# A change to a kernel

A Trainium2 kernel in Tile. Each change is traced through the code before it is run; then its result is given, and at the end why.

## The inputs

From the reference program:

~~~python
D_MODEL = 1024
BATCH = 1
SEQ = 512
DEPTH = 2
HEAD_DIM = 64
ROT_DIM = HEAD_DIM // 4
ROPE_THETA = 500000.0
A_HEADS = (D_MODEL // 2) // (2 * HEAD_DIM)
B_HEADS = (D_MODEL // 2) // HEAD_DIM
KV_LORA = D_MODEL // 4
IDX_HEADS = 4
IDX_DIM = 64
TOPK_MAX = 256
QBLOCK = 128
C_WIDTH = D_MODEL // 2
CONV_W = 3
POOL_WINDOWS = (2, 4, 8, 16)
POOL_WIDTH = D_MODEL // 2
POOL_GROUP = POOL_WIDTH // len(POOL_WINDOWS)
MEM_LEN = 256
X_HEADS = 4
X_HEAD_DIM = D_MODEL // 8
D_FF = 4 * D_MODEL
EPS = 1e-6
N_EVEN = (DEPTH + 1) // 2
N_ODD = DEPTH // 2
EVEN_SPLITS = (A_HEADS * 2 * HEAD_DIM, A_HEADS * 2 * HEAD_DIM, A_HEADS * 2 * HEAD_DIM,
               B_HEADS * HEAD_DIM, KV_LORA, IDX_HEADS * IDX_DIM, IDX_DIM, IDX_HEADS)
EVEN_IN = sum(EVEN_SPLITS)
ODD_SPLITS = (C_WIDTH, C_WIDTH, C_WIDTH, POOL_WIDTH)
ODD_IN = sum(ODD_SPLITS)
DEPTH_2 = 1
MIX_WIDTH = D_MODEL
MLSTM_WIDTH = MIX_WIDTH // 2
ATTN_WIDTH = MIX_WIDTH - MLSTM_WIDTH
MLSTM_HEADS = 4
MLSTM_QKV_BLOCK = 4
def setup_inputs(seed=0):
    out = dict(first_inputs(seed))
    for name, value in second_inputs(seed + 1).items():
        if name != "x":
            out[name + "_2"] = value
    return out
def setup_inputs(seed=0):
    import zlib
    import numpy as np
    out = dict(_drawn_inputs(seed))
    spreads = {}
    factors = {'g_xattn': 8.0,
     'g_mem': 5.953,
     'gq_x': 8.0,
     'gk_x': 8.0,
     'g_kv_b': 5.274,
     'gq_b': 8.0,
     'gk_b': 7.635,
     'g_kidx': 3.253,
     'pool_scale': 3.425,
     'b_ada_2': 6.75,
     'norm1_g_2': 8.0,
     'conv_b_2': 8.0,
     'b_igate_2': 171.256,
     'b_fgate_2': 3.873,
     'mlstm_norm_g_2': 64.0,
     'mlstm_skip_2': 8.0,
     'q_norm_g_2': 8.0,
     'k_norm_g_2': 8.0,
     'rel_bias_2': 8.0,
     'norm2_g_2': 8.0,
     'b_router_2': 22.88}
    for name, (base, spread) in spreads.items():
        noise = np.random.default_rng([zlib.crc32(name.encode()), seed]).standard_normal(out[name].shape)
        drawn = base * np.exp(spread * noise) if base else spread * noise
        out[name] = jnp.asarray(drawn.astype(out[name].dtype))
    for name, factor in factors.items():
        out[name] = (out[name] * factor).astype(out[name].dtype)
    return out
~~~

## The kernel

This version passes the check below. Parts that the changes do not touch are left out, as marked.

~~~python
# ... lines 1 to 6 stand in the diff
from concourse import mybir
from concourse._compat import with_exitstack
F32 = mybir.dt.float32
F32R = mybir.dt.float32r
BF16 = mybir.dt.bfloat16
I32 = mybir.dt.int32
AF = mybir.ActivationFunctionType
OP = mybir.AluOpType
# ... lines 15 to 17 left out
D = 1024
S = 512
KT = D // 128
TT = S // 128
EPS = 1e-6
# ... lines 23 to 25 left out
COLS = (("g_mix", 16), ("g_xattn", 16), ("g_mem", 16), ("g_mlp", 16), ("norm1_g_2", 8), ("norm2_g_2", 8),
# ... lines 27 to 33 left out
def offsets(table):
    o, d = 0, {}
    for nm, n in table:
        d[nm] = (o, n)
# ... lines 38 to 40 left out
ROW, NROW = offsets(ROWS)
class Net:
# ... lines 43 to 53 left out
    def later(self, n, fn):
        self.due.append((self.now + n, fn))
    def tick(self):
        self.now += 1
        while True:
            for j, (t, fn) in enumerate(self.due):
                if t <= self.now:
                    del self.due[j]
                    fn()
                    break
            else:
                return
    def drain(self):
        while self.due:
            self.tick()
    def weave(self, main, *others):
        for _ in main:
            for g in others:
                next(g, None)
            self.tick()
    def evac(self, dst, src, scale=None):
        nc = self.nc
        self.flip ^= 1
        if self.flip:
            if scale is None:
                nc.vector.tensor_copy(dst, src)
            else:
                nc.vector.tensor_scalar(dst, src, scale, None, op0=OP.mult)
        else:
            nc.scalar.activation(dst, src, AF.Copy, scale=1.0 if scale is None else scale)
    def split(self, hi, lo, src, scale=None, eng=None):
        nc = self.nc
        eng = eng or nc.vector
        nc.scalar.activation(hi, src, AF.Copy, scale=1.0 if scale is None else scale)
        h = hi.bitcast(F32)
        if scale is None:
            eng.tensor_tensor(lo, src, h, op=OP.subtract)
        else:
            eng.scalar_tensor_tensor(lo, src, scale, h, op0=OP.mult, op1=OP.subtract)
    def mm3(self, ps, lh, ll, rh, rl, start, stop):
        mm = self.nc.tensor.matmul
        mm(ps, lh, rh, start=start, stop=False)
        mm(ps, lh, rl, start=False, stop=False)
        mm(ps, ll, rh, start=False, stop=stop)
    def bank(self, shape, name):
        return self.ps.tile(shape, F32, tag="mm", name=name, bufs=6)
    def small(self, shape, tag, bufs=None):
        return self.sm.tile(shape, F32, tag=tag, name=tag, bufs=bufs)
    def wload(self, ap, kt, c):
        nc = self.nc
        raw = self.wp.tile([128, kt, c], F32, tag="wr", name="wr", bufs=3)
        o = 0
        for w in ap:
            n = w.shape[1]
            nc.sync.dma_start(raw[:, :, o:o + n], w.rearrange("(k p) c -> p k c", p=128))
            o += n
        hi = self.wp.tile([128, kt, c], F32R, tag="wh", name="wh", bufs=4)
        lo = self.wp.tile([128, kt, c], F32R, tag="wl", name="wl", bufs=4)
        self.wflip ^= 1
        self.split(hi, lo, raw, eng=nc.gpsimd if self.lo_pool and self.wflip else nc.vector)
        return hi, lo
    def log_exp(self):
# ... lines 116 to 125 stand in the diff
        nc.vector.tensor_tensor(t, v, r, op=OP.mult)
        nc.vector.scalar_tensor_tensor(t, t, -0.5, r, op0=OP.mult, op1=OP.mult)
        nc.vector.scalar_tensor_tensor(r, t, 1.5, r, op0=OP.add, op1=OP.mult)
# ... lines 129 to 135 stand in the diff
              for k in range(0, kt, half)]
        for g in range(0, tiles, group):
            ps = {i: self.bank([128, n], "mm_tok") for i in range(g, min(g + group, tiles))}
            for c, (wh, wl) in enumerate(ws):
                for i, p in ps.items():
                    o = slice(i * 128, (i + 1) * 128)
                    for j in range(min(half, kt - c * half)):
                        k = c * half + j
# ... lines 144 to 150 stand in the diff
        for c in range(0, m, per):
            g = min(per, m - c)
            wh, wl = self.wload([w[:, c * 128:(c + g) * 128]], kt, g * 128)
            for j in range(g):
                ps = self.bank([128, n], "mm_feat")
                s = slice(j * 128, (j + 1) * 128)
                for k in order:
                    self.mm3(ps, wh[:, k, s], wl[:, k, s], xh[:, k], xl[:, k], k == order[0], k == order[-1])
                yield c + j, ps
    def transposes(self, blocks, p=128):
        pt = self.ps.tile([128, 4, 128], F32, tag="tp", name="tp")
# ... lines 162 to 176 stand in the diff
            if step:
                step(k)
            self.square(ss, src[:, k], k, even)
        return ss
    def square(self, ss, src, k, even=False):
        nc = self.nc
        if k == 0:
            nc.scalar.activation(ss, src, AF.Square)
        else:
            sq = self.wk.tile(list(ss.shape), F32, tag="sq", name="sq")
            nc.scalar.activation(sq, src, AF.Square)
            (nc.vector if k == KT - 1 or even and k % 2 else nc.gpsimd).tensor_tensor(ss, ss, sq, op=OP.add)
    def norm(self, gcol, row=False, src=None, n=S, xh=None, xl=None, even=False):
        src = self.xT if src is None else src
        if xh is None:
# ... lines 192 to 200 stand in the diff
        for t in range(nt):
# ... lines 202 to 216 stand in the diff
        self.cp = cp = pool("const", bufs=1)
        self.res = pool("res", bufs=1)
        self.sm = pool("small", bufs=3)
        self.ps = pool("ps", bufs=2, space=PSUM)
        self.xs = pool("xs", bufs=1, side="right")
        self.dense = ctx.enter_context(ExitStack())
        self.wk = self.dense.enter_context(tc.tile_pool(name="work", bufs=2, side="right"))
        self.wts()
        self.kvs = ctx.enter_context(ExitStack())
        self.xT = self.res.tile([128, KT, S], F32, name="xT")
        self.par = cp.tile([128, NCOL], F32, name="par")
        nc.scalar.dma_start(self.par, a["par"])
        for k in range(0, KT, 2):
            nc.sync.dma_start(self.xT[:, k:k + 2], a["xT"][k * 128:(k + 2) * 128].rearrange("(k p) s -> p k s", p=128))
        self.ident = cp.tile([128, 128], F32, name="ident")
        nc.scalar.dma_start(self.ident, a["c_ident"])
        self.row = cp.tile([128, NROW], F32, name="row")
        nc.scalar.dma_start(self.row, a["row"].to_broadcast([128, NROW]))
        self.ones = cp.tile([128, 128], F32, name="ones")
        nc.vector.memset(self.ones, 1.0)
        self.identb = cp.tile([128, 128], BF16, name="identb")
        nc.vector.tensor_copy(self.identb, self.ident)
        caus = cp.tile([128, 128], F32, name="causf")
        nc.gpsimd.memset(caus, 0.0)
        nc.gpsimd.affine_select(out=caus, in_=caus, pattern=[[-1, 128]], compare_op=OP.is_ge, fill=NEG,
# ... lines 242 to 247 left out
        for nm, sc in (("gq_a", 0.125), ("gq_b", 0.125), ("q_norm_g_2", 0.125), ("gq_x", 128 ** -0.5),
                       ("g_sub_a", 0.8)):
            g = self.g(nm)
# ... lines 251 to 253 left out
        self.wp = self.dense_w.enter_context(self.tc.tile_pool(name="wts", bufs=3, side="right"))
    def g(self, nm, i=0, n=None):
        r, m = COL[nm]
        n = m if n is None else n
        return self.par[:, r + i * n:r + (i + 1) * n]
    def r(self, nm):
        o, n = ROW[nm]
        return self.row[:, o:o + n]
    def add_x(self, m, ps):
        self.nc.vector.tensor_tensor(self.xT[:, m], self.xT[:, m], ps, op=OP.add)
# ... lines 264 to 305 left out
        if nm in ROW:
# ... lines 307 to 312 left out
    def rope(self, x, nh, c, s, i, vec=False):
        eng = self.nc.vector if vec else self.nc.gpsimd
# ... lines 315 to 321 left out
    def head_norm(self, dst, ps, nh, e, rs, vec=False):
        nc = self.nc
        sq = self.wk.tile([128, nh * e], F32, tag="sq", name="sq")
        sc = 1.0 if rs is None else rs
        nc.scalar.activation(sq, ps, AF.Square, scale=sc)
        if not vec:
            nc.scalar.activation(dst.rearrange("p h e -> p (h e)"), ps, AF.Copy, scale=sc)
        ss = self.small([128, nh], "hn_s")
        nc.vector.tensor_reduce(ss, sq.rearrange("p (h e) -> p h e", h=nh), axis=AX.X, op=OP.add)
        nc.vector.tensor_scalar(ss, ss, 1.0 / e, EPS, op0=OP.mult, op1=OP.add)
        r = self.rsqrt(ss, nh, rs if vec else None)
        src = ps.rearrange("p (h e) -> p h e", h=nh) if vec else dst
        (nc.vector if vec else nc.gpsimd).tensor_tensor(dst, src, r[:, :, None].to_broadcast([128, nh, e]), op=OP.mult)
    def scores(self, qT, kT, n, mask=None, mask_at=0):
        nc = self.nc
        ps = self.bank([128, n], "at_s")
        nc.tensor.matmul(ps, qT, kT, start=True, stop=True)
        if mask is not None:
            nc.tensor.matmul(ps[:, mask_at:], self.identb, mask, start=False, stop=True, skip_group_check=True)
        return ps
    def exp_rows(self, ps, n, sums):
        nc = self.nc
        mx = self.small([128, 1], "sx_m", 6)
        nc.vector.tensor_reduce(mx, ps, axis=AX.X, op=OP.max, negate=True)
        p = self.at.tile([128, n], F32, tag="p", name="p", bufs=8)
        nc.scalar.activation(p, ps, AF.Exp, bias=mx, accum_out=sums)
        return p
    def rows_T(self, p, nk):
        pt = self.transposes([p[:, k * 128:(k + 1) * 128] for k in range(nk)])
        PT = self.at.tile([128, 4, 128], F32, tag="pt", name="pt", bufs=3)
        self.evac(PT[:, 0:nk], pt[:, 0:nk])
        return PT
    def even_mixer(self):
        nc, a = self.nc, self.a
        with ExitStack() as c:
            pool = lambda name, **k: c.enter_context(self.tc.tile_pool(name=name, **k))
# ... lines 358 to 364 stand in the diff
                self.log_exp()
                tab = {nm: self.rope_gain(mp, nm, sin, cos)
                       for nm in ("gq_a", "gk_a", "gq_b", "gk_b", "g_kidx", "one")}
                lv = tp.tile([128, 4, 64], F32, name="lv")
                nc.scalar.dma_start(lv.rearrange("p j e -> p (j e)"), a["lam"].to_broadcast([128, 256]))
# ... lines 370 to 372 left out
                nc.scalar.activation(ls, ls, AF.Exp)
                nc.vector.tensor_scalar(nlam, ls[:, 1:2], ls[:, 0:1], -0.2, op0=OP.subtract, op1=OP.add)
            self.at = pool("mix0a", bufs=2)
# ... lines 376 to 380 left out
            def ckv(i, ps):
                o = slice(i * 128, (i + 1) * 128)
                ck = mp.tile([128, 2, 128], F32, tag="ck", name="ck", bufs=2)
                kk = mp.tile([128, 2, 64], F32, tag="kk", name="kk", bufs=2)
                ss = self.small([128, 2], "hn_s")
                sq = self.wk.tile([128, 320], F32, tag="sq", name="sq")
                nc.scalar.activation(sq[:, 0:256], ps[:, 0:256], AF.Square, scale=rc[:, 0, i:i + 1],
                                     accum_out=ss[:, 0:1])
                nc.scalar.activation(sq[:, 256:], ps[:, 256:320], AF.Square, scale=rc[:, 1, i:i + 1],
                                     accum_out=ss[:, 1:2])
                nc.vector.tensor_scalar(ss, ss, EPS, None, op0=OP.add)
                r = self.rsqrt(ss, 2, rs[:, i:i + 1])
                nc.scalar.activation(ck.rearrange("p j c -> p (j c)"), ps[:, 0:256], AF.Copy, scale=r[:, 0:1])
                nc.scalar.activation(kk[:, 0], ps[:, 256:320], AF.Copy, scale=r[:, 1:2])
                self.rope(kk[:, 0:1], 1, *tab["g_kidx"], i)
                nc.gpsimd.tensor_copy(kk[:, 1:2], kk[:, 0:1])
                def turn():
                    pt = self.transposes([ck[:, 0], ck[:, 1], kk.rearrange("p h e -> p (h e)")])
                    for j in range(2):
                        self.split(ckT[0][:, j, o], ckT[1][:, j, o], pt[:, j], self.g("g_kv_b")[:, j:j + 1])
                    self.evac(kiT[:, o], pt[:, 2], self.g("g_kidx"))
                self.later(2, turn)
            def qi(i, ps):
                q4 = mp.tile([128, 4, 64], F32, tag="ck", name="q4", bufs=2)
                nc.scalar.activation(q4.rearrange("p h e -> p (h e)"), ps[:, 0:256], AF.Copy, scale=rs[:, i:i + 1])
                nc.vector.tensor_scalar(wi[:, i], ps[:, 256:260], rs[:, i:i + 1], 0.0625, op0=OP.mult, op1=OP.mult)
                self.rope(q4, 4, *tab["one"], i)
                def turn():
                    pt = self.transposes([q4[:, 2 * j:2 * j + 2].rearrange("p h e -> p (h e)") for j in range(2)])
# ... lines 410 to 418 stand in the diff
                yield
                isc = [None]
                for i in range(1, TT):
                    n = (i + 1) * 128
                    acc = mp.tile([128, n], F32, name=f"isc{i}")
                    for h in range(4):
                        b = slice(64 * (h % 2), 64 * (h % 2) + 64)
                        ps = self.scores(qiT[b, h // 2, i * 128:n], kiT[b, 0:n], n)
                        r = self.at.tile([128, n], F32, tag="p", name="relu", bufs=8)
# ... lines 428 to 432 left out
                    nc.gpsimd.affine_select(out=acc[:, i * 128:], in_=acc[:, i * 128:], pattern=[[-1, 128]],
                                            compare_op=OP.is_ge, fill=NEG, base=0, channel_multiplier=1)
                    isc.append(acc)
                    yield
                for i in range(1, TT):
                    acc = isc[i]
                    for n in range(16):
# ... lines 440 to 442 left out
                        if n % 2:
                            yield
# ... lines 445 to 447 left out
            def heads(dst, nm, rs_on):
                def done(i, ps):
                    vec = i % 2 == 0
                    t = self.wk.tile([128, 8, 64], F32, tag="hd", name="hd", bufs=4)
                    self.head_norm(t, ps, 8, 64, rs[:, i:i + 1] if rs_on else None, vec)
                    self.rope(t, 8, *tab[nm], i, vec)
                    def turn():
                        pt = self.transposes([t[:, 2 * j:2 * j + 2].rearrange("p h e -> p (h e)") for j in range(4)])
                        self.evac(dst[:, :, i * 128:(i + 1) * 128], pt, self.g(nm))
                    self.later(2, turn)
                return done
            def values(dst, rs_on):
                return lambda i, ps: self.evac(dst[:, i], ps, rs[:, i:i + 1] if rs_on else None)
# ... lines 461 to 476 left out
            def attn_a():
                def norm_a(h, po, r0):
                    oa = self.wk.tile([128, TT, 128], F32, tag="hd", name="oa", bufs=4)
                    nc.scalar.activation(oa, po, AF.Copy)
                    f = self.small([128, TT], "a_v")
                    sq = self.wk.tile([128, TT, 128], F32, tag="sq", name="sq")
# ... lines 483 to 490 left out
                    def turn():
# ... lines 492 to 524 left out
            def attn_b():
                qbT = self.qbT
                for hp in range(4):
                    po = self.bank([128, S], "mm_o")
                    for i in range(TT):
                        n = (i + 1) * 128
                        P = []
# ... lines 532 to 538 left out
            def mix_b(hp, i, po, P):
                n = (i + 1) * 128
                PT = []
                for m, (p, sums) in enumerate(P):
                    rr = self.small([128, 1], "b_r")
                    nc.vector.reciprocal(rr, sums)
                    if m:
                        nc.scalar.activation(p, p, AF.Copy, scale=rr)
# ... lines 547 to 549 left out
                def out():
                    for k in range(i + 1):
                        for m in range(2):
                            e = (2 * hp + m) * 64
                            nc.tensor.matmul(po[64 * m:64 * m + 64, i * 128:n], vb[:, k, e:e + 64], PT[m][:, k],
                                             start=k == 0, stop=k == i, skip_group_check=True)
                    if i == TT - 1:
                        self.split(yh[:, 4 + hp], yl[:, 4 + hp], po)
                self.later(1, out)
            self.weave(proj_a(), steps)
            pb = proj_b()
            aa = attn_a()
            yh = self.xs.tile([128, KT, S], F32R, tag="xh", name="yh")
            yl = self.xs.tile([128, KT, S], F32R, tag="xl", name="yl")
            for j, _ in enumerate(pb):
                next(steps, None)
                if j < 8 or j % 2:
                    next(aa, None)
                self.tick()
            self.weave(aa, steps)
            for _ in steps:
                pass
            fill = iter(())
            if "xa0" in self.stages:
                fill = self.mem_kv(0, mp, ("qaT", "kaT", "va"))
            self.weave(attn_b(), fill)
            for _ in fill:
                self.tick()
            self.drain()
            for m, ps in self.proj_feat(yh, yl, a["w_out_e"][0], KT):
                self.add_x(m, ps)
    def mem_kv(self, l, pool, tags):
        nc, a = self.nc, self.a
        kvp = self.kvs.enter_context(self.tc.tile_pool(name=f"kv{l}", bufs=1, side="right"))
        kT = kvp.tile([128, 4, 256], F32, name=f"kx{l}")
        v = kvp.tile([128, 2, 512], F32, name=f"vx{l}")
        self.kv[l] = kT, v
        memT = pool.tile([128, KT, 256], F32, tag=tags[0], name="memT")
# ... lines 588 to 605 stand in the diff
            pool = lambda name, **k: c.enter_context(self.tc.tile_pool(name=name, **k))
            mp = pool(f"xa{l}", bufs=1)
            self.at = pool(f"xa{l}a", bufs=2)
            tags = ("memT", "mh", "ml")
            if l not in self.kv:
                for _ in self.mem_kv(l, mp, tags):
                    self.tick()
            kT, v = self.kv[l]
# ... lines 614 to 623 stand in the diff
                for hp in range(2):
                    ps = self.bank([128, 2, 256], "at_x")
                    for m in range(2):
                        nc.tensor.matmul(ps[:, m], qT[:, 2 * hp + m, o], kT[:, 2 * hp + m], start=True, stop=True)
                    mx = self.small([128, 2], "sx_m", 6)
                    nc.vector.tensor_reduce(mx, ps, axis=AX.X, op=OP.max, negate=True)
                    p = self.at.tile([128, 2, 256], F32, tag="p", name="p", bufs=4)
                    sums = self.small([128, 2], "a_s", 4)
                    for m in range(2):
                        nc.scalar.activation(p[:, m], ps[:, m], AF.Exp, bias=mx[:, m:m + 1],
# ... lines 634 to 638 left out
                    def turn(p=p, hp=hp):
                        PT = self.rows_T(p.rearrange("p m k -> p (m k)"), 4)
                        def out():
                            for m in range(2):
                                e = (2 * hp + m) * 128
                                for k in range(2):
                                    nc.tensor.matmul(po[:, 2 * hp + m], v[:, k, e:e + 128], PT[:, 2 * m + k],
# ... lines 646 to 670 stand in the diff
        nc, a = self.nc, self.a
        G = 4
        with self.tc.tile_pool(name=f"mlp{l}", bufs=2) as hp, ExitStack() as c:
            self.lo_pool = False
# ... lines 675 to 692 stand in the diff
                pass
            self.lo_pool = True
    def odd_mixer(self):
        nc, a = self.nc, self.a
        with self.tc.tile_pool(name="mix1", bufs=2) as mp:
            cnt = mp.tile([128, 4, 16], F32, name="cnt", bufs=1)
# ... lines 699 to 705 stand in the diff
            def one(c):
                (_, ps), = self.proj_feat(xh, xl, w[:, c * 128:(c + 1) * 128], 1)
                return ps
            for g in range(4):
# ... lines 710 to 716 stand in the diff
                    nc.gpsimd.memset(t[:, 0:step], 0.0)
                    nc.gpsimd.tensor_tensor(t[:, step:], s[:, step:], s[:, :16 + S - step], op=OP.add)
                    s, step = t, step * 2
                p = mp.tile([128, S], F32, tag="g1", name="pooled")
                nc.vector.scalar_tensor_tensor(p, s[:, 16:], 1.0 / win, z[:, 16:], op0=OP.mult, op1=OP.subtract)
                nc.vector.tensor_tensor(p[:, 0:16], s[:, 16:32], cnt[:, g], op=OP.mult)
                nc.vector.tensor_tensor(p[:, 0:16], p[:, 0:16], z[:, 16:32], op=OP.subtract)
                def pooled(g=g, p=p):
                    ps = self.bank([128, S], "mm_p")
                    nc.tensor.matmul(ps, wpool[:, g], p, start=True, stop=True)
                    self.split(yh[:, 4 + g], yl[:, 4 + g], ps, self.g("pool_scale")[:, g:g + 1])
                self.later(2, pooled)
                self.tick()
            cw = self.g("conv_w")
            for c in range(4):
                g1 = mp.tile([128, S], F32, tag="g1", name="g1")
                nc.vector.tensor_tensor(g1, one(4 + c), rb, op=OP.mult)
                self.tick()
                g2 = mp.tile([128, S], F32, tag="g2", name="g2")
                nc.vector.tensor_tensor(g2, one(8 + c), rb, op=OP.mult)
# ... lines 737 to 743 left out
                nc.gpsimd.tensor_tensor(g2, g2, rb, op=OP.mult)
                nc.vector.tensor_tensor(g2, g2, one(c), op=OP.mult)
                self.split(yh[:, c], yl[:, c], g2)
            self.drain()
            for m, ps in self.proj_feat(yh, yl, a["w_out_o"][0], KT):
                self.add_x(m, ps)
    def modulation(self, mp):
# ... lines 751 to 753 left out
        nc.scalar.activation(cT, self.g("c_2"), AF.Exp, scale=-1.0)
# ... lines 755 to 757 left out
        for g in range(3):
            ps = self.bank([128, 512], "mm_ada")
            for k in range(KT):
# ... lines 761 to 766 left out
                yield
            row = mp.tile([1, 2048], F32, tag="mrow", name="mrow")
            for q in range(4):
                self.evac(row[:, q * 512:(q + 1) * 512], ps[32 * q:32 * q + 1])
            yield
            pm = self.ps.tile([128, 16], F32, tag="tp", name="tp_m")
            for j in range(16):
                nc.tensor.matmul(pm[:, j:j + 1], row[:, j * 128:(j + 1) * 128], self.ones[0:1, 0:1],
                                 start=True, stop=True, skip_group_check=True)
            o = slice(16 * g, 16 * g + 16)
            nc.vector.tensor_tensor(mod[:, o], pm, self.g("b_ada_2")[:, o], op=OP.add)
    def norm_mod(self, gcol, i):
        nc = self.nc
# ... lines 780 to 787 stand in the diff
            t = self.wk.tile([128, S], F32, tag="sq", name="nm")
            nc.scalar.activation(t, self.xT[:, k], AF.Copy, scale=gs[:, k:k + 1])
            (nc.gpsimd if k % 2 else nc.vector).tensor_tensor(t, t, rb, op=OP.mult)
            nc.scalar.activation(xh[:, k], t, AF.Identity, bias=sh[:, k:k + 1])
            nc.vector.scalar_tensor_tensor(xl[:, k], t, sh[:, k:k + 1], xh[:, k].bitcast(F32),
                                           op0=OP.add, op1=OP.subtract)
        return xh, xl
    def mixer2(self):
        nc, a, tc = self.nc, self.a, self.tc
        self.log_exp()
        if self.mod is None:
            with tc.tile_pool(name="mod", bufs=1) as p:
                for _ in self.modulation(p):
                    pass
        with ExitStack() as c:
# ... lines 803 to 806 left out
            with tc.tile_pool(name="bias", bufs=1) as bp:
# ... lines 808 to 813 left out
                for j in range(2):
                    ps = self.bank([8, 512], "mm_b")
                    nc.tensor.matmul(ps, rel, hot[:, j * 512:(j + 1) * 512], start=True, stop=True)
                    self.evac(tb[:, j * 512:(j + 1) * 512], ps)
# ... lines 818 to 821 left out
            xh, xl = self.norm_mod(self.g("norm1_g_2"), 0)
# ... lines 823 to 829 left out
            def part(off, nh, first):
                def done(i, ps):
                    o = slice(i * 128, (i + 1) * 128)
                    if off:
                        pg = ps[:, 0:16].rearrange("p (d g h) -> p d g h", d=2, g=2)
                        dg = gt[:, i].rearrange("p (d g h) -> p d g h", d=2, g=2)
# ... lines 836 to 838 left out
                    if nh:
                        t = self.wk.tile([128, nh, 64], F32, tag="hd", name="hd", bufs=4)
                        self.head_norm(t, ps[:, off:off + nh * 64], nh, 64, None)
                        def turn():
# ... lines 843 to 876 left out
            self.drain()
            self.dense_w.close()
            yh = self.y = self.xs.tile([128, KT, S], F32R, tag="xh", name="yh"), \
                self.xs.tile([128, KT, S], F32R, tag="xl", name="yl")
            self.at = c2.enter_context(tc.tile_pool(name="mix2a", bufs=2))
# ... lines 882 to 888 left out
            self.drain()
# ... lines 890 to 895 left out
            self.drain()
# ... lines 897 to 904 left out
    def proj_late(self, xh, xl, w, m, early, late, group=4):
        ps, ws = {}, {}
# ... lines 907 to 920 left out
    def mlstm(self, mp, lp, gt, xm, og):
        nc, a = self.nc, self.a
        E = lp.tile([128, 3, 4, 4], F32, name="E")
        for j, nm in enumerate(("w_q_blk_2", "w_k_blk_2", "w_v_blk_2")):
# ... lines 925 to 930 left out
        for d in range(2):
            s = 1 if d == 0 else -1
            for dst, keep, fill in ((tri, 1.0, 0.0), (negm, 0.0, NEG)):
                nc.gpsimd.memset(dst[:, d], keep)
                nc.gpsimd.affine_select(out=dst[:, d], in_=dst[:, d], pattern=[[s, 128]], compare_op=OP.is_ge,
                                        fill=fill, base=0, channel_multiplier=-s)
# ... lines 937 to 947 left out
        nc.scalar.activation(e, e, AF.Exp, scale=-1.0)
        nc.scalar.activation(ln, e, AF.Ln, bias=1.0)
# ... lines 950 to 967 left out
            t = self.wk.tile([128, S], F32, tag="hd", name="cv", bufs=4)
# ... lines 969 to 995 left out
        for d in range(2):
            conv(1 + d)
            pb = self.bank([4, S], "mm_rb")
# ... lines 999 to 1004 left out
            for n in range(TT):
# ... lines 1006 to 1008 left out
                src = pa[:, o][:, rev]
                dst = mr[:, d, o][:, rev]
# ... lines 1011 to 1036 left out
        yh, yl = self.y
        def head(h):
            nm = lp.tile([128, 2, S], F32, tag="nm", name="nmr", bufs=2)
# ... lines 1040 to 1050 left out
        ready = head(0)
        yield False
        for h in range(4):
            nm, q, k = ready
            P = mp.tile([128, 4, 640], F32, tag="P", name="P")
            hm = lp.tile([128, TT, 128], F32, tag="hm", name="hm")
            ss = self.sm.tile([128, TT], F32, tag="ml_s", name="ml_s")
            def blocks(j, h=h, nm=nm, q=q, k=k, P=P):
                ps = self.bank([128, S], "at_g")
                nc.tensor.matmul(ps, k[:, j * 128:(j + 1) * 128], q, start=True, stop=True)
                for d in range(2):
                    for t in (range(j + 1) if d else range(j, TT)):
                        x = nm[:, d, t * 128:(t + 1) * 128]
                        b = t if d else t + 1
                        dst = P[:, j, b * 128:(b + 1) * 128]
# ... lines 1066 to 1075 left out
            def read(t, h=h, P=P, hm=hm, ss=ss):
# ... lines 1077 to 1090 left out
                sq = lp.tile([128, 128], F32, tag="zd", name="sqh", bufs=2)
                nc.scalar.activation(sq, hm[:, t], AF.Square, accum_out=ss[:, t:t + 1])
            def finish(h=h, hm=hm, ss=ss):
# ... lines 1094 to 1097 left out
                def turn():
                    pt = self.transposes([hm[:, t] for t in range(TT)])
                    y = self.wk.tile([128, S], F32, tag="hd", name="ym", bufs=4)
# ... lines 1101 to 1109 left out
            if h < 3:
                ready = head(h + 1)
# ... lines 1112 to 1117 left out
    def dilated(self, qT, kT, v, tbd):
        nc, at = self.nc, self.at
        yh, yl = self.y
        d = tbd[:]
        tr = {}
        for hp in range(4):
            for m in range(2):
                tr[hp, m] = at.tile([128, 896], F32, tag="tr", name="tr", bufs=4)
# ... lines 1126 to 1141 left out
            for i in range(TT):
# ... lines 1143 to 1147 left out
                for m in range(2):
# ... lines 1149 to 1152 left out
                    nc.vector.tensor_tensor_reduce(p[m], ps, tr[hp, m][:, s], 1.0, -3e38, OP.add, OP.max, mx[:, m:m + 1])
                nc.vector.tensor_scalar(mx, mx, -1.0, None, op0=OP.mult)
                for m in range(2):
                    nc.scalar.activation(p[m], p[m], AF.Exp, bias=mx[:, m:m + 1], accum_out=sums[:, m:m + 1])
# ... lines 1157 to 1159 left out
                nc.scalar.activation(p[1], p[1], AF.Copy, scale=rr[:, 1:2])
                self.later(3, lambda u=(hp, i, p, po): turns(*u))
                yield
    def moe(self):
        nc, a, tc, ctx = self.nc, self.a, self.tc, self.ctx
        E, CAP, NW = 16, 64, (11, 1, 3)
        if self.mod is None:
            with tc.tile_pool(name="mod", bufs=1) as p:
                for _ in self.modulation(p):
                    pass
# ... lines 1170 to 1175 left out
        wr = mo.tile([128, KT, E], F32, name="wr_r")
# ... lines 1177 to 1181 left out
        pb = self.bank([128, KT * E], "mm_rb")
        nc.tensor.matmul(pb, self.ones, wr.rearrange("p k e -> p (k e)"), start=True, stop=True)
        bias = mo.tile([128, E], F32, name="rbias")
        nc.vector.tensor_reduce(bias, pb.rearrange("p (k e) -> p e k", k=KT), axis=AX.X, op=OP.add)
# ... lines 1186 to 1189 left out
        yield
        pl = self.bank([128, S], "mm_r")
        ss = self.wk.tile([128, S], F32, tag="ss", name="ss", bufs=1)
        for k in range(KT):
            self.square(ss, self.xT[:, k], k)
            yield
        for k in range(KT):
# ... lines 1197 to 1203 stand in the diff
        early = ctx.enter_context(ExitStack())
        wpool.append(early.enter_context(tc.tile_pool(name="expwc", bufs=NW[2], side="right")))
        raw = ep.tile([128, S], F32, tag="hid", name="lraw")
        nc.vector.tensor_copy(raw, pl)
# ... lines 1208 to 1210 left out
        nc.vector.tensor_tensor(lg, lg, rs[:, :, None].to_broadcast([128, TT, E]), op=OP.mult)
# ... lines 1212 to 1215 left out
        nc.scalar.activation(lg, lg, AF.Exp)
# ... lines 1217 to 1220 left out
        pt = self.bank([E, S], "mm_a")
        for t in range(TT):
            nc.tensor.transpose(pt[:, t * 128:(t + 1) * 128], aff[:, t], self.ident)
# ... lines 1224 to 1226 left out
        for _ in range(CAP // 8):
# ... lines 1228 to 1233 left out
        pt = self.bank([128, TT, E], "mm_k")
        for t in range(TT):
            nc.tensor.transpose(pt[:, t], q[:, t * 128:(t + 1) * 128], self.ident[:E, :E])
        qt = mo.tile([128, TT, E], F32, name="qt")
        nc.vector.tensor_copy(qt, pt)
        hh = self.xs.tile([128, TT, D], F32R, tag="xh", name="hh2")
        hl = self.xs.tile([128, TT, D], F32R, tag="xl", name="hl2")
        for t in range(TT):
            for k in range(0, KT, 4):
                pt = self.transposes([self.xT[:, k + j, t * 128:(t + 1) * 128] for j in range(4)])
                pt = pt.rearrange("p j c -> p (j c)")
                raw = ep.tile([128, 512], F32, tag="hid", name="raw")
                o = slice(k * 128, (k + 4) * 128)
# ... lines 1247 to 1286 left out
        def block(b, pool):
            nonlocal xg, G, parts
            xg = pool.tile([128, KT, 256], F32, tag="xg", name="xg", bufs=1)
            G = ep.tile([128, TT, 4, CAP], F32R, tag="G", name="G")
# ... lines 1291 to 1293 left out
        for e in range(E):
# ... lines 1295 to 1299 left out
            for f in range(0, 2048, 1024):
# ... lines 1301 to 1313 left out
                for i in range(2):
                    hid = ep.tile([128, 512], F32, tag="hid", name="hid")
# ... lines 1316 to 1329 left out
            cols = [slice(0, D)] if e < E - 1 else [slice(0, 512), slice(512, 768), slice(768, D)]
            for c in cols:
# ... lines 1332 to 1344 left out
                yh = ep2.tile([128, n], F32R, tag="yh", name="yeh")
                yl = ep2.tile([128, n], F32R, tag="yl", name="yel")
# ... lines 1347 to 1364 left out
def bucket_table():
    half, exact = 16, 8
# ... lines 1367 to 1390 left out
    for nm, n in COLS:
# ... lines 1392 to 1402 left out
    out.update((nm, f(nm)) for nm in (*inputs, *CONSTS) if nm not in used)
# ... lines 1404 to 1420 left out
~~~

## The check

Each version is built for the chip and then run in the instruction-level simulator with its race detector on. The run must end, and the outputs must be finite and agree with the reference within bounds. A version can fail by a data race, a semaphore race, a deadlock, NaN or inf, wrong values, a read of memory that it has not written, or a refusal by the build. The simulator fills memory that was never written with NaN and refuses most reads of bytes that still belong to an earlier tile. Tile gives a tile its slot at its first write; tiles of one tag take their slots in the order in which the code first writes them, while other ready work may be reordered; a deadlock over slots is found when the kernel is built. The race detector takes semaphore waits and drains, with what follows from them, as order. Queue order serves between TensorE's matmuls and transposes, except in the row-tile case below; on another engine it does not order a compute instruction's write after an earlier compute instruction's read, whatever the distance. It also counts as data races, when nothing orders them, two engines on one PSUM bank and 32-partition quadrant, reads included; two matmuls from different row tiles of one tiling mode into one bank and quadrant; and two Pool instructions in which different Q7 cores both read or both write the same 16 partitions, the cores being counted from each operand's start partition. A wait on an engine's compute instruction covers its earlier compute instructions. Most reads of SBUF or PSUM bytes last written under another tensor's name are refused, padding included.

## Change 1, to the kernel above

~~~diff
--- before.py
+++ after.py
@@ -1,6 +1,7 @@
 import math
 from collections import deque
 from contextlib import ExitStack
+from types import SimpleNamespace
 import numpy as np
 import concourse.bass as bass
 import concourse.tile as tile
@@ -116,10 +117,10 @@
         self.tc.keep_in_program_order(self.nc.scalar.add_instruction(mybir.InstLoadActFuncSet(
             name=self.nc.get_next_instruction_name(), act_func_set_id=6, engine=mybir.EngineType.Activation,
             ins=[], outs=[])))
-    def rsqrt(self, v, n, scale=None):
+    def rsqrt(self, v, n, scale=None, dst=None):
         nc = self.nc
         p = v.shape[0]
-        r = self.sm.tile([p, n], F32, tag="rq_r", name="rq_r")
+        r = dst if dst is not None else self.sm.tile([p, n], F32, tag="rq_r", name="rq_r")
         t = self.sm.tile([p, n], F32, tag="rq_t", name="rq_t")
         nc.scalar.activation(t, v, AF.Ln)
         nc.scalar.activation(r, t, AF.Exp, scale=-0.5)
@@ -129,7 +130,7 @@
         if scale is not None:
             nc.vector.tensor_scalar(r, r, scale, None, op0=OP.mult)
         return r
-    def proj_tok(self, xh, xl, w, n, done, tiles=TT, kt=KT, group=TT):
+    def proj_tok(self, xh, xl, w, n, done, tiles=TT, kt=KT, group=TT, norm=None, at=2):
         half = max(1, CH // n)
         w = w if isinstance(w, list) else [w]
         ws = [self.wload([v[k * 128:min(k + half, kt) * 128] for v in w], min(half, kt - k), n)
@@ -144,7 +145,10 @@
                         self.mm3(p, xh[:, k, o], xl[:, k, o], wh[:, j], wl[:, j], k == 0, k == kt - 1)
                     if c == len(ws) - 1:
                         done(i, p)
-                yield
+                    if norm and at == 0:
+                        norm.rest()
+                    at -= 1
+                    yield
     def proj_feat(self, xh, xl, w, m, kt=KT, n=S, order=None):
         order = order or range(kt)
         per = max(1, CH // (kt * 128))
@@ -162,15 +166,6 @@
         for j, b in enumerate(blocks):
             self.nc.tensor.transpose(pt[:, j, :p], b, self.ident[:p, :p])
         return pt
-    def bcast_rows(self, cols, n=TT):
-        nc = self.nc
-        dg = self.wk.tile([128, n, 128], F32, tag="ss", name="diag", bufs=1)
-        for t in range(n):
-            nc.vector.tensor_scalar(dg[:, t], self.ident, cols[:, t:t + 1], None, op0=OP.mult)
-        pb = self.bank([128, n * 128], "mm_bc")
-        for t in range(n):
-            nc.tensor.matmul(pb[:, t * 128:(t + 1) * 128], self.ones, dg[:, t], start=True, stop=True)
-        return pb
     def squares(self, src, n=S, step=None, even=False):
         ss = self.wk.tile([128, n], F32, tag="ss", name="ss", bufs=1)
         for k in range(KT):
@@ -192,9 +187,15 @@
             xh = self.xs.tile([128, KT, n], F32R, tag="xh", name="xh")
             xl = self.xs.tile([128, KT, n], F32R, tag="xl", name="xl")
         ss = self.squares(src, n, lambda k: self.split(xh[:, k], xl[:, k], src[:, k], gcol[:, k:k + 1]), even)
-        rs, rb = self.rms_cols(ss, n, row)
-        return xh, xl, rs, rb
-    def rms_cols(self, ss, n, row):
+        late = SimpleNamespace()
+        def rest():
+            if row:
+                late.rb = self.rms_rows(ss, n)
+            else:
+                late.rs = self.rms_cols(ss, n)
+        late.rest = rest
+        return xh, xl, late
+    def rms_cols(self, ss, n=S):
         nc = self.nc
         nt = n // 128
         pc = self.ps.tile([128, nt], F32, tag="tp", name="tp_c")
@@ -202,15 +203,22 @@
             nc.tensor.matmul(pc[:, t:t + 1], ss[:, t * 128:(t + 1) * 128], self.ones[:, 0:1], start=True, stop=True)
         v = self.small([128, nt], "rs_v")
         nc.vector.tensor_scalar(v, pc, 1.0 / D, EPS, op0=OP.mult, op1=OP.add)
-        r = self.rsqrt(v, nt)
         rs = self.small([128, nt], "rs_c", 2)
-        nc.vector.tensor_copy(rs, r)
-        rb = None
-        if row:
-            pb = self.bcast_rows(rs, nt)
-            rb = self.wk.tile([128, n], F32, tag="rb", name="rb", bufs=1)
-            nc.scalar.copy(rb, pb)
-        return rs, rb
+        return self.rsqrt(v, nt, dst=rs)
+    def rms_rows(self, ss, n=S):
+        nc = self.nc
+        pb = self.bank([128, n], "mm_bc")
+        nc.tensor.matmul(pb, self.ones, ss, start=True, stop=True)
+        v = self.wk.tile([128, n], F32, tag="ss", name="rv", bufs=1)
+        r = self.wk.tile([128, n], F32, tag="rb", name="rb", bufs=1)
+        t = self.wk.tile([128, n], F32, tag="sq", name="rt")
+        nc.vector.tensor_scalar(v, pb, 1.0 / D, EPS, op0=OP.mult, op1=OP.add)
+        nc.scalar.activation(t, v, AF.Ln)
+        nc.scalar.activation(r, t, AF.Exp, scale=-0.5)
+        nc.vector.tensor_tensor(t, v, r, op=OP.mult)
+        nc.vector.scalar_tensor_tensor(t, t, -0.5, r, op0=OP.mult, op1=OP.mult)
+        nc.vector.scalar_tensor_tensor(r, t, 1.5, r, op0=OP.add, op1=OP.mult)
+        return r
     def setup(self):
         nc, tc, ctx, a = self.nc, self.tc, self.ctx, self.a
         pool = lambda name, **k: ctx.enter_context(tc.tile_pool(name=name, **k))
@@ -358,7 +366,7 @@
             self.mp = mp = pool("mix0", bufs=1)
             w = a["w_in_e"][0]
             self.log_exp()
-            xh, xl, rs, _ = self.norm(self.g("g_mix", 0, 8), even=True)
+            xh, xl, late = self.norm(self.g("g_mix", 0, 8), even=True)
             nlam = mp.tile([128, 1], F32, name="nlam")
             with self.tc.tile_pool(name="mix0t", bufs=1) as tp:
                 sin, cos = self.rope_tables(tp)
@@ -410,9 +418,16 @@
                     self.evac(qiT[:, :, i * 128:(i + 1) * 128], pt[:, 0:2])
                 self.later(1, turn)
             rc = mp.tile([128, 2, TT], F32, name="rc")
-            nc.vector.tensor_scalar(rc[:, 0], rs, 1.0 / 16, None, op0=OP.mult)
-            nc.vector.tensor_scalar(rc[:, 1], rs, 1.0 / 8, None, op0=OP.mult)
-            self.weave(self.proj_tok(xh, xl, [w[:, 2048:2304], w[:, 2560:2624]], 320, ckv))
+            def rest():
+                nonlocal rs
+                late.rest()
+                rs = mp.tile([128, TT], F32, name="rs0")
+                nc.vector.tensor_copy(rs, late.rs)
+                nc.vector.tensor_scalar(rc[:, 0], rs, 1.0 / 16, None, op0=OP.mult)
+                nc.vector.tensor_scalar(rc[:, 1], rs, 1.0 / 8, None, op0=OP.mult)
+            rs = None
+            self.weave(self.proj_tok(xh, xl, [w[:, 2048:2304], w[:, 2560:2624]], 320, ckv,
+                                     norm=SimpleNamespace(rest=rest), at=6))
             self.weave(self.proj_tok(xh, xl, [w[:, 2304:2560], w[:, 2624:2628]], 260, qi))
             sel = [self.caus]
             def select():
@@ -588,18 +603,18 @@
         nc.sync.dma_start(memT, a["memT"].rearrange("(k p) s -> p k s", p=128))
         mh = pool.tile([128, KT, 256], F32R, tag=tags[1], name="mh")
         ml = pool.tile([128, KT, 256], F32R, tag=tags[2], name="ml")
-        _, _, rs, _ = self.norm(self.g("g_mem", l, 8), src=memT, n=256, xh=mh, xl=ml)
+        _, _, late = self.norm(self.g("g_mem", l, 8), src=memT, n=256, xh=mh, xl=ml)
         yield
         def keys(i, ps):
             t = self.wk.tile([128, 4, 128], F32, tag="hd", name="hd", bufs=4)
-            self.head_norm(t, ps, 4, 128, rs[:, i:i + 1])
+            self.head_norm(t, ps, 4, 128, late.rs[:, i:i + 1])
             def turn():
                 pt = self.transposes([t[:, j] for j in range(4)])
                 self.evac(kT[:, :, i * 128:(i + 1) * 128], pt, self.g("gk_x", l, 1))
             self.later(2, turn)
-        yield from self.proj_tok(mh, ml, a["wkv_x"][l][:, 0:512], 512, keys, tiles=2)
+        yield from self.proj_tok(mh, ml, a["wkv_x"][l][:, 0:512], 512, keys, tiles=2, norm=late, at=4)
         yield from self.proj_tok(mh, ml, a["wkv_x"][l][:, 512:1024], 512,
-                                 lambda i, ps: self.evac(v[:, i], ps, rs[:, i:i + 1]), tiles=2)
+                                 lambda i, ps: self.evac(v[:, i], ps, late.rs[:, i:i + 1]), tiles=2)
     def cross(self, l):
         nc, a = self.nc, self.a
         with ExitStack() as c:
@@ -614,10 +629,11 @@
             fill = iter(())
             if l == 0 and "xa1" in self.stages:
                 fill = self.mem_kv(1, mp, tags)
-            xh, xl, rs, _ = self.norm(self.g("g_xattn", l, 8))
+            xh, xl, late = self.norm(self.g("g_xattn", l, 8))
             qT = mp.tile([128, 4, S], F32, name="qxT")
             yh = mp.tile([128, 4, S], F32R, name="yxh")
             yl = mp.tile([128, 4, S], F32R, name="yxl")
+            ready = set()
             def attend(i):
                 o = slice(i * 128, (i + 1) * 128)
                 po = self.bank([128, 4, 128], "mm_o")
@@ -646,25 +662,43 @@
                                                      start=k == 0, stop=k == 1, skip_group_check=True)
                             if hp == 1:
                                 self.split(yh[:, :, o], yl[:, :, o], po)
+                                ready.add(i)
                         self.later(1, out)
                     self.later(1 + hp, turn)
             def query(i, ps):
                 t = self.wk.tile([128, 4, 128], F32, tag="hd", name="hd", bufs=4)
-                self.head_norm(t, ps, 4, 128, rs[:, i:i + 1])
+                self.head_norm(t, ps, 4, 128, late.rs[:, i:i + 1], vec=i % 2 == 1)
                 def turn():
                     pt = self.transposes([t[:, j] for j in range(4)])
                     self.evac(qT[:, :, i * 128:(i + 1) * 128], pt, self.g("gq_x", l, 1))
                     self.later(1, lambda: attend(i))
-                self.later(1, turn)
-            self.weave(self.proj_tok(xh, xl, a["wq_x"][l], 512, query, group=1))
+                self.later(2, turn)
+            def project(half):
+                o = slice(half * 256, half * 256 + 256)
+                if half == 0:
+                    ws.extend(self.wload([a["wo_x"][l][:, c * 256:(c + 1) * 256]], 4, 256) for c in range(4))
+                for m in range(KT):
+                    wh, wl = ws[m // 2]
+                    ps = self.bank([128, 256], "mm_feat")
+                    for k in range(4):
+                        self.mm3(ps, wh[:, k, m % 2 * 128:(m % 2 + 1) * 128], wl[:, k, m % 2 * 128:(m % 2 + 1) * 128],
+                                 yh[:, k, o], yl[:, k, o], k == 0, k == 3)
+                    nc.vector.tensor_tensor(self.xT[:, m, o], self.xT[:, m, o], ps, op=OP.add)
+                    yield
+            self.weave(self.proj_tok(xh, xl, a["wq_x"][l], 512, query, group=1, norm=late), fill)
+            ws = []
+            first = project(0)
             while self.due:
-                next(fill, None)
+                if next(fill, self) is self and ready >= {0, 1}:
+                    next(first, None)
                 self.tick()
             for _ in fill:
                 self.tick()
             self.drain()
-            for m, ps in self.proj_feat(yh, yl, a["wo_x"][l], KT, kt=4):
-                self.add_x(m, ps)
+            for _ in first:
+                pass
+            for _ in project(1):
+                pass
         if l == 1:
             self.kvs.close()
     def mlp(self, l):
@@ -675,18 +709,31 @@
             fill = iter(())
             if l == 1 and "mix2" in self.stages:
                 fill = self.modulation(c.enter_context(self.tc.tile_pool(name="mod", bufs=1)))
-            xh, xl, _, rb = self.norm(self.g("g_mlp", l, 8), row=True)
-            for f in range(0, 32, G):
-                hh = hp.tile([128, G, S], F32R, tag="hh", name="hh")
-                hl = hp.tile([128, G, S], F32R, tag="hl", name="hl")
-                for j, ps in self.proj_feat(xh, xl, a["w_up"][l][:, f * 128:(f + G) * 128], G):
-                    t = self.wk.tile([128, S], F32, tag="sq", name="up")
-                    nc.vector.tensor_tensor(t, ps, rb, op=OP.mult)
-                    u = self.wk.tile([128, S], F32, tag="hd", name="up2", bufs=4)
-                    nc.vector.scalar_tensor_tensor(u, t, 0.0, t, op0=OP.max, op1=OP.mult)
-                    self.split(hh[:, j], hl[:, j], u)
-                for m, ps in self.proj_feat(hh, hl, a["w_down"][l][f * 128:(f + G) * 128], KT, kt=G):
+            xh, xl, late = self.norm(self.g("g_mlp", l, 8), row=True)
+            up = self.proj_feat(xh, xl, a["w_up"][l], 32)
+            hid = {}
+            def act(f, ps):
+                g, j = divmod(f, G)
+                if j == 0:
+                    hid[g] = [hp.tile([128, G, S], F32R, tag=nm, name=nm) for nm in ("hh", "hl")]
+                t = self.wk.tile([128, S], F32, tag="sq", name="up")
+                nc.vector.tensor_tensor(t, ps, late.rb, op=OP.mult)
+                u = self.wk.tile([128, S], F32, tag="hd", name="up2", bufs=4)
+                nc.vector.scalar_tensor_tensor(u, t, 0.0, t, op0=OP.max, op1=OP.mult)
+                self.split(hid[g][0][:, j], hid[g][1][:, j], u)
+            for g in range(32 // G):
+                for f in range(G * g + (g > 0), min(G * g + G + 1, 32)):
+                    _, ps = next(up)
+                    if f == 0:
+                        late.rest()
+                    self.later(2, lambda u=(f, ps): act(*u))
+                    self.tick()
+                if g == 32 // G - 1:
+                    self.drain()
+                for m, ps in self.proj_feat(*hid[g], a["w_down"][l][g * G * 128:(g + 1) * G * 128], KT, kt=G):
                     self.add_x(m, ps)
+                    if m == 0:
+                        self.tick()
                     if m % 2:
                         next(fill, None)
             for _ in fill:
@@ -699,7 +746,7 @@
             nc.sync.dma_start(cnt, a["c_cnt"][None].to_broadcast([128, 4, 16]))
             wpool = mp.tile([128, 4, 128], F32, name="wpool", bufs=1)
             nc.sync.dma_start(wpool, a["w_pool"][0].rearrange("g c d -> c g d"))
-            xh, xl, _, rb = self.norm(self.g("g_mix", 1, 8), row=True)
+            xh, xl, late = self.norm(self.g("g_mix", 1, 8), row=True)
             yh = mp.tile([128, KT, S], F32R, name="yh1", bufs=1)
             yl = mp.tile([128, KT, S], F32R, name="yl1", bufs=1)
             w = a["w_in_o"][0]
@@ -710,7 +757,11 @@
                 win = 2 << g
                 z = mp.tile([128, 16 + S], F32, tag="z", name="z")
                 nc.gpsimd.memset(z[:, 0:16], 0.0)
-                nc.vector.tensor_tensor(z[:, 16:], one(12 + g), rb, op=OP.mult)
+                ps = one(12 + g)
+                if g == 0:
+                    late.rest()
+                    rb = late.rb
+                nc.vector.tensor_tensor(z[:, 16:], ps, rb, op=OP.mult)
                 s, step = z, 1
                 while step < win:
                     t = mp.tile([128, 16 + S], F32, tag=f"zs{step % 3}", name="zs")
@@ -780,8 +831,7 @@
         sh, sc = self.mod[:, i * 8:i * 8 + 8], self.mod[:, i * 8 + 8:i * 8 + 16]
         gs = self.small([128, 8], "gs", 1)
         nc.vector.scalar_tensor_tensor(gs, sc, 1.0, gcol, op0=OP.add, op1=OP.mult)
-        ss = self.squares(self.xT)
-        _, rb = self.rms_cols(ss, S, True)
+        rb = self.rms_rows(self.squares(self.xT))
         xh = self.xs.tile([128, KT, S], F32R, tag="xh", name="xh")
         xl = self.xs.tile([128, KT, S], F32R, tag="xl", name="xl")
         for k in range(KT):
@@ -1197,7 +1247,7 @@
             j = k % 4
             nc.tensor.matmul(pl[32 * j:32 * j + 32], wg[:, k], self.xT[:, k], start=k < 4, stop=k >= 4,
                              skip_group_check=True, tile_position=(0, 32 * j))
-        rs, _ = self.rms_cols(ss, S, False)
+        rs = self.rms_cols(ss)
         self.dense.close()
         ep = pool("exp", 2, side="right")
         wpool.append(pool("expwb", NW[1], side="right"))
~~~

### Trace

1. Hunks, in order.
   - Import of `SimpleNamespace`; no memory.
   - `rsqrt` gains `dst`, so the result may land in the caller's tile instead of `rq_r`.
   - `proj_tok` gains `norm` and `at`. Its `yield` moves from after the tile loop to inside it, one per (chunk, tile).
   - `bcast_rows` is removed.
   - `norm` returns `late`. Tag `ss` (bufs=1) stays live until `late.rest()`.
   - `rms_cols` / `rms_rows`: tags `tp`, `rs_v`, `rs_c`, `mm`, `ss`, `rb`, `sq`.
   - `even_mixer`: `rs0` and `rc` are filled by a delayed `rest`, `at=6`.
   - `mem_kv`: `norm=late, at=4`.
   - `cross`: the fill moves into the query weave; `project(half)` replaces `proj_feat`; set `ready`.
   - `mlp`: software pipeline over `up`, with `hh`/`hl` and `later(2)`.
   - `odd_mixer`, `norm_mod`, `moe`: callers adapted.

2. `rsqrt` and `rms_cols`. `dst=rs` is a [128, nt] tile of `rs_c`, first written by the `Exp` activation and then read by the three vector lines, all under that name. Legal; closed.

3. `rms_rows`. `ones` [128,128] times `ss` [128,n] puts the column sum on every partition, which is the old `bcast_rows` result before the rsqrt. n=512 fp32 is 2 KiB, one bank. `rv` takes tag `ss` (bufs=1), so its write waits for the matmul that reads the old `ss`; the bank `pb` does not depend on `rv`'s slot. VectorE reads only one PSUM operand. Closed.

4. `proj_tok` timing fixes the hidden constant `CH`. In `cross`, `group=1` and `at=2`: trips 0, 1, 2 are chunks c=0, 1, 2 of tile 0, and `norm.rest()` runs after trip 2. `query(0)` reads `late.rs` in the last chunk, before that trip's rest test. So the last chunk must be at least c=3, giving `len(ws)` >= 4. From above: with `group=1` every chunk is read again by tile 3, and `wh` has `bufs=4`, so more than 4 chunks could not be held even by the earlier code. Hence `len(ws)` = 4, half = 2, `CH` from 1024 to 1535. The `[..., 4, 256]` loads in `project` fit that.

5. The other `at` values. `even_mixer`, n=320: half is 3 or 4, so `ws` is 3 or 2. With 3 chunks and four tiles, trip 6 precedes the first `done` at trip 8. At 1280 or more there would be 2 chunks and `done` at trip 4, too early; the line defining `CH` is left out, and 1024 fits every use. `mem_kv`, n=512, two tiles: rest is at trip 4 and first `done` at trip 6. `nonlocal rs` binds `even_mixer`'s own `rs`, set to None before the weave and to `rs0` at trip 6. Closed for CH=1024.

6. Finer yields in `even_mixer`. Within its own projection each `done` is still followed by at least the ticks it had, so turns likely do not come too late for their readers. `yh` shares tag `xh` (bufs=1) with the input, and `attn_a` may write `yh` in code before the last projection reads of `xh`. Could that lock? If the query projection comes first, its four banks are already held and its four weight chunks are loaded, so its remaining matmuls are ready work that may go ahead and release `xh`. The body of `proj_b` is left out; no failure follows from printed lines.

7. `cross(0)`, first trips of the new weave: `self.weave(self.proj_tok(xh, xl, a["wq_x"][l], 512, query, group=1, norm=late), fill)`, with `fill = self.mem_kv(1, mp, tags)` when "xa1" is in the stages.
   - Query start: four `wload` calls fill all four `wh` and all four `wl` slots. Call them W0 to W3.
   - Trip 0: tile 0, chunk 0 first-writes query bank Q0. Then `next(fill)` #1 runs `self.norm` on `memT`.
   - Trip 1: tile 0, chunk 1. Then `next(fill)` #2 enters the keys `proj_tok`: four `wload` calls (W4 to W7), then the matmul of key tile 0, chunk 0 into bank K0, then its yield.
   - Trip 2: chunk 2, `late.rest()`; `next(fill)` #3 first-writes K1.
   - Trip 3: chunk 3, `query(0)`.
   - Trip 4: tile 1, chunk 0 first-writes Q1. Q2 comes at trip 8 and Q3 at trip 12.

8. First the `ss` slot. `next(fill)` #1 writes a second `ss` while the first awaits its reader at trip 2. Does this lock? That reader needs the first `ss`, `ones` and a `tp` slot; no `tp` tile that depends on the second `ss` is written before it in the code. It is ready work and may go ahead, so the first `ss` is released. Closed by `pc = self.ps.tile([128, nt], F32, tag="tp", name="tp_c")`.

9. Now the weight slots against the banks. When can W4 take a slot? Only when one of W0 to W3 is released. W0 is read in chunk 0 of every query tile, the last at trip 12, writing Q3: `for g in range(0, tiles, group)` runs over the same `ws`. W1 to W3 are likewise last read by tile 3. So W4 waits for matmuls into Q3.
   When can Q3 be first written? All banks come from `return self.ps.tile(shape, F32, tag="mm", name=name, bufs=6)`, one tag, whose tiles are first written in code order. K0 and K1 stand between Q0 and Q1, so Q1, Q2 and Q3 wait for K0's first write.
   When can K0 be first written? Its first matmul is `mm(ps, lh, rh, start=start, stop=False)` with `rh` = the `wh` slice of W4. It needs W4.
   The cycle is K0 -> W4 -> release of W0 -> Q3 -> K0.

10. Can it be cut? Six banks do not help, since the wait is on tag order rather than on a free bank. Reordering other ready work does not help: every query matmul beyond tile 0 needs Q1 or later. `wl` has the same four slots and the same lifetime. A larger `CH` (two chunks per projection, so 2+2 slots) would cut it, but by step 4 `query(0)` would then read `late.rs` before it exists, which is a build-time Python error. The earlier code did not have the pattern: fill ran in `while self.due:` after the whole query weave, when every query bank already stood ahead of K0. The even mixer's `mem_kv(0)` is woven into `attn_b`, which loads no weights in the lines shown.

11. Remaining places. In `project`, [128, 256] banks are added into `xT[:, m, o]`; `ready >= {0, 1}` guards half 0 so that `yh` is written first; half 1 follows `drain()`. In `mlp`, `act(3)` is due after the tick of f=4, before the down projection of group 0, and `act(4)` runs at the `m == 0` tick; group 7 drains. `late.rest()` at f=0 precedes the first `act`. In `odd_mixer`, `rest` precedes the first use of `rb`. In `moe`, `rms_cols(ss)` returns `rs` alone, which matches the new assignment. No other fault.

12. Weighing. The slot cycle in `cross(0)` follows from `wh` bufs=4, `group=1`, the single `mm` tag and the fill's early bank writes; no schedule avoids it while tag order holds. It needs the "xa1" stage, which a complete run includes. The open points of steps 5 and 6 are only possible. The forecast is that the build finds a deadlock over slots in the cross-attention query projection.

Verdict before the run: it deadlocks (chance of passing: 10 in 100).

### Result

The version deadlocked.

~~~text
DeadlockException: Deadlock detected!
Tile wr_3781 (needed by I-3782, InstDMACopy from kernel.py::109) is waiting for a slot of tag 'wr' (without tag= or offset=, a tile's tag is its name) of pool 'wts' (bufs=3); all of that tag's slots are held by wr_3763, wr_3769, wr_3775.
Tile wh_3765 (needed by I-3767, InstActivation from kernel.py::88) is waiting for a slot of tag 'wh' (without tag= or offset=, a tile's tag is its name) of pool 'wts' (bufs=4); all of that tag's slots are held by wh_3680, wh_3686, wh_3692, wh_3698.
If the tiles on a line above must be live at the same time, raise bufs= for their tag or give some of them another tag.
  line 1467, in kernel: with tile.TileContext(nc) as tc:
~~~

## Trying a fix

Step 9 found it: wh_3680, wh_3686, wh_3692 and wh_3698 are its W0 to W3, wh_3765 its W4, and wr_3781 the fourth key load behind them. The repair keeps the weave but starts `fill` once Q3 stands ahead of K0, at trip 12.

~~~diff
--- before.py
+++ after.py
@@ -686,5 +686,8 @@
                     nc.vector.tensor_tensor(self.xT[:, m, o], self.xT[:, m, o], ps, op=OP.add)
                     yield
-            self.weave(self.proj_tok(xh, xl, a["wq_x"][l], 512, query, group=1, norm=late), fill)
+            for j, _ in enumerate(self.proj_tok(xh, xl, a["wq_x"][l], 512, query, group=1, norm=late)):
+                if j >= 12:
+                    next(fill, None)
+                self.tick()
             ws = []
             first = project(0)
~~~

At trip 12 Q3 has its first write before `fill` runs its norm; K0 follows at trip 13. The remaining query matmuls then need no later bank, so W0 to W3 are released and W4 to W7 can load. The query's `ss` also has its reader by then. `project` loads only after `fill` ends. The remaining risk is a fault in the later stages, `mlp` to `moe`, that this deadlock hid, and the left-out lines there. Chance of passing: 80 in 100.

The patched version passed the check.

The pass confirms that starting `fill` at trip 12 cures the fault; the patched version was not run on a chip. It gives up the weave over the query's first twelve trips. The 12 rests on four chunks, which the left-out `CH` line sets; with another number of chunks Q3 would be first written at another trip. Only the fill's second `next` has to wait; starting its norm earlier was not tried.

## Why change 1 failed

The rule that decides the case is among the stated checks: tiles of one tag are first written in code order. A free bank among the six of tag `mm` is therefore no help to a later query tile while the key bank ahead of it lacks its weights. Before the change the fill began in `while self.due:`, after every query bank had been first written.

On a chip. The build stops while the instructions are being ordered, so no program exists and nothing reaches a chip.

The trace in hindsight. The forecast was right. Step 9 decided it, with the trip order from step 7; the message shows the weight side, while the bank link comes from the code.

Steps 4 and 5 inferred the size of `CH`, whose line is left out, from its uses. The four holders of `wh` fit four query chunks, and the pass of the patched version closes the doubt over when `late.rs` and `rs0` exist. Step 6 rested on the left-out `proj_b`; the same pass, with those lines unchanged, settles it for the simulator. The trace named no second fault, and the run showed none.

To carry over. When a generator that loads weights and writes banks is woven into a projection that rereads its held chunks for each tile, check whether its first bank write falls ahead of the projection's remaining banks in the shared tag while its weights wait for the slots that projection still holds.
